# A change to a kernel

A Trainium2 kernel in raw Bass for eight cores. Each change is traced through the code before it is run; then its result is given, and at the end why.

## The inputs

From the reference program:

~~~python
D_MODEL = 1024
BATCH = 8
SEQ = 2048
DEPTH = 1
PLE_DIM = 256
D_FF = 2816
CONV_CH = 512
CONV_K = 3
SSM_WIDTH = 512
SSM_GROUP = 16
SSM_GROUPS = SSM_WIDTH // SSM_GROUP
SSM_STATE = 64
ALPHA = (2.0 * DEPTH) ** 0.25
BETA = (8.0 * DEPTH) ** -0.25
LN_EPS = 1e-5
IN_COLS = 3 * CONV_CH + SSM_WIDTH + 2 * D_MODEL
def setup_inputs(seed: int = 0) -> dict:
    key = jax.random.key(seed)
    ks = jax.random.split(key, 40)
    f32 = jnp.float32
    nrm = lambda k, shape, s: (jax.random.normal(k, shape, f32) * s)
    L = DEPTH
    def gain(k):
        return 1.0 + nrm(k, (L, D_MODEL), 0.01)
    def bias(k, n=D_MODEL):
        return nrm(k, (L, n), 0.01)
    n_idx = jnp.arange(SSM_STATE, dtype=f32)
    lam_re = -0.5 + nrm(ks[20], (L, SSM_GROUPS, SSM_STATE), 0.01)
    lam_im = math.pi * n_idx[None, None, :] + nrm(ks[21], (L, SSM_GROUPS, SSM_STATE), 0.01)
    log_step = jax.random.uniform(ks[22], (L, SSM_GROUPS), f32,
                                  math.log(0.001), math.log(0.1))
    return {
        "x": jax.random.normal(ks[0], (BATCH, SEQ, D_MODEL), f32),
        "p": jax.random.normal(ks[1], (DEPTH, BATCH, SEQ, PLE_DIM), f32),
        "ffn1_w_in": nrm(ks[2], (L, D_MODEL, 2 * D_FF), D_MODEL ** -0.5),
        "ffn1_w_out": nrm(ks[3], (L, D_FF, D_MODEL), BETA * D_FF ** -0.5),
        "ln1_g": gain(ks[4]),
        "ln1_b": bias(ks[5]),
        "mix_w_in": nrm(ks[6], (L, D_MODEL, IN_COLS), D_MODEL ** -0.5),
        "conv_w": nrm(ks[7], (L, CONV_K, CONV_CH), CONV_K ** -0.5),
        "conv_b": bias(ks[8], CONV_CH),
        "conv_w_out": nrm(ks[9], (L, CONV_CH, D_MODEL), BETA * CONV_CH ** -0.5),
        "ssm_lam_re": lam_re,
        "ssm_lam_im": lam_im,
        "ssm_log_step": log_step,
        "ssm_b_re": nrm(ks[23], (L, SSM_GROUPS, SSM_STATE, SSM_GROUP), (2.0 * SSM_GROUP) ** -0.5),
        "ssm_b_im": nrm(ks[24], (L, SSM_GROUPS, SSM_STATE, SSM_GROUP), (2.0 * SSM_GROUP) ** -0.5),
        "ssm_c_re": nrm(ks[25], (L, SSM_GROUPS, SSM_GROUP, SSM_STATE), (2.0 * SSM_STATE) ** -0.5),
        "ssm_c_im": nrm(ks[26], (L, SSM_GROUPS, SSM_GROUP, SSM_STATE), (2.0 * SSM_STATE) ** -0.5),
        "ssm_d": nrm(ks[27], (L, SSM_GROUPS, SSM_GROUP), 1.0),
        "ssm_w_glu": nrm(ks[28], (L, SSM_WIDTH, 2 * D_MODEL), BETA * SSM_WIDTH ** -0.5),
        "mix_w_out": nrm(ks[29], (L, D_MODEL, D_MODEL), BETA * D_MODEL ** -0.5),
        "ln2_g": gain(ks[10]),
        "ln2_b": bias(ks[11]),
        "ffn2_w_in": nrm(ks[12], (L, D_MODEL, 2 * D_FF), D_MODEL ** -0.5),
        "ffn2_w_out": nrm(ks[13], (L, D_FF, D_MODEL), BETA * D_FF ** -0.5),
        "ln3_g": gain(ks[14]),
        "ln3_b": bias(ks[15]),
        "ple_w_in": nrm(ks[16], (L, PLE_DIM, D_MODEL), BETA * PLE_DIM ** -0.5),
        "ple_w_gate": nrm(ks[17], (L, D_MODEL, D_MODEL), D_MODEL ** -0.5),
        "ln4_g": gain(ks[18]),
        "ln4_b": bias(ks[19]),
    }
~~~

## The kernel

This version passes the check below. Parts that the changes do not touch are left out, as marked.

~~~python
import math
from contextlib import ExitStack
import numpy as np
import concourse.bass as bass
import concourse.mybir as mybir
from concourse.bass_utils import run_bass_kernel_spmd
F32 = mybir.dt.float32
BF16 = mybir.dt.bfloat16
U8 = mybir.dt.uint8
AF = mybir.ActivationFunctionType
ALU = mybir.AluOpType
D = 1024
SEQ = 2048
DFF = 2816
NF = DFF // 128
NJ = NF // 2
PLE = 256
ALPHA = 2.0 ** 0.25
EPS = 1e-5
NCORES = 8
PT_AFTER = (31, 32, 33, 34)
TP_AFTER = (35, 37, 39, 41)
NM = 6
MIX_UNITS = [(ft, th) for ft in range(8) for th in range(2)]
WCH = [(0, 6), (6, 12), (12, 17), (17, 22)]
KB = 1024
def chunk_of(k):
    return [i for i, (a, b) in enumerate(WCH) if a <= k < b][0]
def mixer_order():
    def cc(ct):
        return [("cc", ct, th) for th in range(2)]
    def cb(ct):
        return [("cb", ct, th) for th in range(2)]
    gc = [("gc", ft, th) for ft in range(NM) for th in range(2)]
    out = [("su", s) for s in range(8)] + cc(0) + [("ut", q) for q in range(4)]
    out += cc(1) + cb(0) + [("e", 0)] + cc(2) + cb(1) + [("e", 1)] + cc(3) + cb(2) + [("e", 2)] + cb(3) + [("e", 3)]
    out += gc[:9] + [("y", 0), gc[9], ("y", 1), ("y", 2), gc[10], ("y", 3), ("st", 0), ("st", 1), gc[11]]
    out += [("st", 2), ("st", 3)]
    for ft, th in MIX_UNITS:
        if ft >= NM:
            out.append(("gc", ft, th))
        out += [("gs", ft, th), ("ga", ft, th)]
    return out
def psum_order():
    out = []
    for m in range(2):
        for st in range(2):
            for j in range(NJ):
                for f in (2 * j, 2 * j + 1):
                    for th in range(2):
                        out.append(("f", m, st, f, th))
                        if m == 0 and st == 0 and 2 * f + th in PT_AFTER:
                            out.append(("pt", PT_AFTER.index(2 * f + th)))
                        if m == 0 and st == 0 and 2 * f + th in TP_AFTER:
                            out.append(("tp", TP_AFTER.index(2 * f + th)))
            for s in range(9):
                if s < 8:
                    out.append(("o", m, st, s))
                if s > 0:
                    out.append(("t", m, 1 + 2 * st, s - 1))
            if st == 0:
                out += [(k[0], m) + k[1:] for k in mixer_order()]
                for s in range(10):
                    if s < 8:
                        out.append(("mo", m, s))
                    if s > 1:
                        out.append(("t", m, 2, s - 2))
        out += [("pg", m, 0)]
        for s in range(8):
            out += [("pg", m, s + 1)] * (s < 7) + [("pe", m, s)]
    return out
PSN = {k: i for i, k in enumerate(psum_order())}
def weight_order():
    out = []
    for m in range(2):
        for st in range(2):
            out += [("f", m, st, j) for j in range(NJ)]
            if st == 0:
                out += [("su", m), ("cc", m, 0), ("cb", m), ("cc", m, 1)] + [("gc", m, q) for q in range(3)]
                out += [("gs", m, q) for q in range(3)] + [("gc", m, 3), ("gs", m, 3)]
        out += [("pg", m, hf) for hf in range(2)]
    return out
WKEYS = weight_order()
WN = {k: i for i, k in enumerate(WKEYS)}
def last_use_of_weights(key):
# ... lines 86 to 97 left out
    return ("pg", key[1], 7)
def tile_no(m, ln, s):
    return (m * 4 + ln) * 8 + s
def build_program():
    nc = bass.Bass("TRN2", target_bir_lowering=False)
    es = ExitStack()
    def din(name, shape):
        return nc.dram_tensor(name, list(shape), F32, kind="ExternalInput").ap()
# ... lines 106 to 109 left out
    wo_d = [din("ffn%d_w_out" % i, (128, NF, D)) for i in (1, 2)]
    lng_d = [din("ln%d_g" % i, (1, D)) for i in range(1, 5)]
    lnb_d = [din("ln%d_b" % i, (1, D)) for i in range(1, 5)]
    mcc_d = din("mix_w_cc_ch", (2, 128, 4096))
    msu_d = din("mix_w_su", (128, 4096))
# ... lines 115 to 124 left out
    cs_d = nc.dram_tensor("phasors", [128, 2, 16, 128], F32).ap()
    out_d = nc.dram_tensor("out", [SEQ, D], F32, kind="ExternalOutput").ap()
    OFF = {}
    cur = 0
    for name, nbytes in (("X", 32 * KB), ("XT", 16 * KB), ("GB", 8 * KB), ("R1", 44 * KB), ("R2", 44 * KB),
                         ("R3", 24 * KB), ("S5C", 24 * KB), ("MISC", 16000)):
        OFF[name] = cur
        cur += nbytes
    arena = es.enter_context(nc.sbuf_tensor("arena", [128, cur], U8))
    def view(off, dtype, shape):
        n = 1
        for s in shape:
            n *= s
        a = arena[:, off:off + n * (4 if dtype == F32 else 2)].bitcast(dtype)
        if len(shape) == 1:
            return a
        names = " ".join("d%d" % i for i in range(len(shape)))
        kw = {"d%d" % i: shape[i] for i in range(len(shape) - 1)}
        return a.rearrange("p (%s) -> p %s" % (names, names), **kw)
    mo = OFF["MISC"]
    def misc(shape, dtype=F32):
        nonlocal mo
        n = 1
        for s in shape:
            n *= s
        v = view(mo, dtype, shape)
        mo = (mo + n * (4 if dtype == F32 else 2) + 63) // 64 * 64
        return v
    R1o, R2o = OFF["R1"], OFF["R2"]
    X = view(OFF["X"], F32, [8, 1024])
    XT = view(OFF["XT"], BF16, [8, 1024])
    GB = view(OFF["GB"], F32, [2, 1024])
    H = view(R1o, BF16, [NF, 1024])
    WOUT = view(R2o, BF16, [NF, 1024])
    WS = [view(OFF["R3"] + 8 * KB * i, BF16, [4096]) for i in range(3)]
    WS8 = [w.rearrange("p (k c) -> p k c", k=8) for w in WS]
    TOEP = view(OFF["S5C"], BF16, [32, 128])
    PT = view(OFF["S5C"] + 8 * KB, BF16, [32, 2, 64])
    QB = view(OFF["S5C"] + 16 * KB, BF16, [16, 2, 128])
    CSP = view(OFF["S5C"], F32, [2, 16, 129])
    IDF = misc([128])
    IDB = misc([128], BF16)
    XBo = mo
    MASK4 = misc([512])
    PWR = misc([2, 16, 8])
    mo = max(mo, XBo + 4 * KB)
    XB = [view(XBo + 2 * KB * i, BF16, [1024]) for i in range(2)]
    CW = misc([4, 4])
    VH = misc([2, 4, 2])
    SC = misc([16, 2])
    RHO = misc([16])
    P128 = misc([2, 16])
    CT = misc([2, 16, 2])
    DSK = misc([32])
    LNS = [misc([6]) for _ in range(2)]
    HALFPI = misc([1])
    ZZ1o = mo
    SM = misc([22, 16])
    PW = misc([2, 16, 9])
    mo = ZZ1o + 4160
    TO = mo
    TMPA = [misc([512]) for _ in range(2)]
# ... lines 187 to 189 left out
    MHALF = misc([1])
    assert mo <= OFF["MISC"] + 16000
    GBs = view(OFF["GB"], F32, [6, 16, 16])
    PN = view(OFF["X"], F32, [16, 2, 128])
    QN = view(OFF["X"] + 16 * KB, F32, [16, 2, 128])
    PNB = view(OFF["X"] + 16 * KB, BF16, [16, 2, 128])
    TMASK = view(OFF["X"] + 24 * KB, F32, [2, 4, 128])
    TA = view(R2o, F32, [16, 128])
    (LR, LI, LS, DT, AA, TH, MAG, ZR, ZI, T1, T2, T3, T4,
     AR, DEN, WR, WI, ER, NI, IR, II) = [SM[:, i, :] for i in range(21)]
    CS = view(R1o, F32, [2, 16, 128])
    SU4 = view(R1o + 16 * KB, BF16, [32, 8, 16])
    UT = view(R1o + 24 * KB, BF16, [32, 128])
    V = view(R1o + 32 * KB, F32, [16, 2, 128])
    TR = [view(R1o + 48 * KB + 4 * KB * i, F32, [4, 2, 128]) for i in range(2)]
    SBF = view(R1o + 56 * KB, BF16, [16, 2, 128])
    CBZ = view(R1o + 64 * KB, BF16, [4, 1024])
    VV = [view(R1o + 72 * KB + 5 * KB * i, F32, [10, 128]) for i in range(2)]
    ZZ = [view(R1o + 82 * KB, F32, [8, 128]), view(ZZ1o, F32, [8, 128])]
    M1 = [view(R1o + o * KB, F32, [1024]) for o in (16, 20, 72, 76, 80, 84)]
    WMO = view(R1o, BF16, [8, 1024])
    MT = [view(R1o + 24 * KB + 4 * KB * i, F32, [2, 512]) for i in range(2)]
    MG = view(R1o + 32 * KB, BF16, [8, 1024])
    STM = view(R1o + 48 * KB, BF16, [8, 512])
    ST_ = view(R1o + 56 * KB, BF16, [4, 1024])
    WPI = view(R1o + 24 * KB, BF16, [2, 1024])
    PTT = view(R1o + 8 * KB, BF16, [2, 1024])
    EEp = [view(R1o + 12 * KB + 4 * KB * i, F32, [1024]) for i in range(2)]
    T0 = view(TO, F32, [1024])
    T_LN = [[T0, T0], [T0, view(R1o + 16 * KB, F32, [1024])], [T0, T0],
            [view(R1o + 20 * KB, F32, [1024]), view(R1o + 28 * KB, F32, [1024])]]
    PSALL = es.enter_context(nc.psum_tensor("psall", [128, 4096], F32))
    def bank(key, h=0):
        b = 2 * (PSN[key] % 4) + h
        return PSALL[:, 512 * b:512 * b + 512]
    def pair(key):
        b = 2 * (PSN[key] % 4)
        return PSALL[:, 512 * b:512 * b + 1024]
    def sem(name):
        return es.enter_context(nc.semaphore(name))
    s_full = sem("psum_full")
    s_free = [sem("psum_free%d" % i) for i in range(4)]
    s_x = [sem("x_loaded%d" % i) for i in range(8)]
# ... lines 233 to 242 left out
    s_cs = [sem("phasors_stored"), sem("phasors_loaded")]
    s_pw = sem("scratch_free")
    s_const = sem("constants")
    s_idf = sem("masks")
    s_v = sem("dve_steps")
    s_a = sem("act_steps")
    s_sq = sem("square_done")
    s_var = sem("variance_done")
    s_z4 = sem("ple_sum_done")
    s_rstd = sem("rstd_done")
    s_y = sem("ln_done")
    s_xb = sem("xb_cast")
    s_ptan = sem("pro_act")
    s_ptdv = sem("pro_dve")
    s_tm = sem("mixer_tmp")
    s_sbf = sem("sbf_done")
    s_silu = sem("silu_done")
    s_sig = sem("sigmoid_done")
    s_conv = sem("conv_done")
    s_z0 = sem("conv_first_term")
    def full(eng, key):
        eng.wait_ge(s_full, PSN[key] + 1)
    def free(ins, key):
        ins.then_inc(s_free[PSN[key] % 4], 1)
    def wait_freed(eng, key):
        eng.wait_ge(s_free[PSN[key] % 4], PSN[key] // 4 + 1)
    x_v = x_d.rearrange("(m c s) d -> m c s d", m=2, s=8)
    o_v = out_d.rearrange("(m c s) d -> m c s d", m=2, s=8)
    def sp_program(sp):
# ... lines 272 to 280 left out
        for m in range(2):
            for ln in range(4):
                if ln == 1:
                    if m == 0:
                        sp.wait_ge(s_cs[0], 16)
                    full(sp, ("o", m, 0, 7))
                    sp.dma_start(out=CS, in_=cs_d).then_inc(s_cs[1], 16)
                if m > 0 or ln > 0:
                    sp.wait_ge(s_y, tile_no(m, ln, 0))
                sp.dma_start(out=GB[:, 0, :], in_=lng_d[ln][0].partition_broadcast(128)).then_inc(s_gb, 16)
                sp.dma_start(out=GB[:, 1, :], in_=lnb_d[ln][0].partition_broadcast(128)).then_inc(s_gb, 16)
            for s in range(8):
                sp.wait_ge(s_y, tile_no(m, 3, s) + 1)
                sp.dma_start(out=o_v[m, :, s, :], in_=X[:, s, :]).then_inc(s_out[s], 16)
                if m == 0:
# ... lines 296 to 299 left out
    def pool_program(pool):
# ... lines 301 to 306 left out
        def slot_of(key):
            n = WN[key]
            if n >= 3:
                full(pool, last_use_of_weights(WKEYS[n - 3]))
            return n % 3
        def load(key, src):
            i = slot_of(key)
            n = 3072 if key[0] == "gc" else 4096
            pool.dma_start(out=WS[i][:, 0:n], in_=src).then_inc(s_ws[i], 16)
        def load_wout(st, ci):
            a, b = WCH[ci]
            pool.dma_start(out=WOUT[:, a:b, :], in_=wo_d[st][:, a:b, :]).then_inc(s_wo[ci], 16)
        def load_xt(m, th):
            pool.dma_start(out=XT[:, :, th * 512:(th + 1) * 512],
                           in_=xt_d[m, th].rearrange("p (k c) -> p k c", k=8)).then_inc(s_xt[th], 16)
        def rstd(m, ln, s):
            n = tile_no(m, ln, s)
            st = LNS[n % 2]
            pool.wait_ge(s_var, n + 1)
            pool.tensor_tensor(st[:, 5:6], st[:, 3:4], MHALF, ALU.pow).then_inc(s_rstd, 1)
# ... lines 327 to 331 left out
        for m in range(2):
            for st in range(2):
                for j in range(NJ):
                    if j + 3 < NJ:
                        load(("f", m, st, j + 3), wi_d[st][j + 3])
                    if j % 2 == 0 and j < 8:
                        if j == 0 and st == 0 and m == 1:
                            full(pool, ("o", 0, 1, 7))
                        if j == 0 and st == 1:
                            full(pool, ("mo", m, 7))
                        ci = j // 2 if m + st > 0 else (1, 2, 3, 0)[j // 2]
                        if m + st == 0 and ci == 0:
                            pool.wait_ge(s_ptdv, 2)
                        load_wout(st, ci)
# ... lines 346 to 374 left out
            for s in range(8):
                if m == 0 and s % 4 == 3:
                    full(pool, ("pg", 0, s))
                    load_xt(1, s // 4)
                if m == 0 and s == 7:
                    for j in (1, 2):
                        load(("f", 1, 0, j), wi_d[0][j])
                rstd(m, 3, s)
    def pe_program(pe):
        order = iter(psum_order())
        def take(key):
            assert next(order) == key, key
            n = PSN[key]
            if n >= 4:
                pe.wait_ge(s_free[n % 4], n // 4)
        def weights(key):
            i = WN[key] % 3
            pe.wait_ge(s_ws[i], 16 * (WN[key] // 3 + 1))
            return i
        def transposes(m, ln, s):
            key = ("t", m, ln, s)
            n = tile_no(m, ln - 1, s)
            pe.wait_ge(s_xb, 24 * m + 8 * (ln - 1) + s + 1)
            take(key)
            psb = bank(key).bitcast(BF16)
            for k in range(8):
                ins = pe.transpose(psb[:, k * 128:(k + 1) * 128], XB[n % 2][:, k * 128:(k + 1) * 128], IDB)
            ins.then_inc(s_full, 1)
        def ffn(m, st):
            for j in range(NJ):
                w = WS8[weights(("f", m, st, j))]
                for fl in range(2):
                    for th in range(2):
                        key = ("f", m, st, 2 * j + fl, th)
                        if j == 0 and fl == 0 and st == 0:
                            pe.wait_ge(s_xt[th], 16 * (m + 1))
                        if j == 0 and fl == 0 and st == 1:
                            for i in range(4):
                                wait_freed(pe, ("t", m, 2, 4 * th + i))
                        take(key)
                        for h in range(2):
                            for k in range(8):
                                ins = pe.matmul(bank(key, h), lhsT=w[:, k, 256 * h + fl * 128:256 * h + fl * 128 + 128],
                                                rhs=XT[:, k, th * 512:(th + 1) * 512], start=k == 0, stop=k == 7)
                        ins.then_inc(s_full, 1)
                        u = 4 * j + 2 * fl + th
                        if m == 0 and st == 0 and u in PT_AFTER:
                            tables_pt(PT_AFTER.index(u))
                        if m == 0 and st == 0 and u in TP_AFTER:
                            tables_tp(TP_AFTER.index(u))
            for s in range(9):
                if s < 8:
                    key = ("o", m, st, s)
                    take(key)
                    for h in range(2):
                        for k in range(NF):
                            if s % 4 == 0 and h == 0:
                                wait_freed(pe, ("f", m, st, k, s // 4))
                            if s == 0 and h == 0 and k in (0, 6, 12, 17):
                                pe.wait_ge(s_wo[chunk_of(k)], 16 * (2 * m + st + 1))
                            ins = pe.matmul(bank(key, h), lhsT=H[:, k, s * 128:(s + 1) * 128],
                                            rhs=WOUT[:, k, h * 512:(h + 1) * 512], start=k == 0, stop=k == NF - 1)
                    ins.then_inc(s_full, 1)
                if s > 0:
                    transposes(m, 1 + 2 * st, s - 1)
        def tables_pt(q):
            if q == 0:
                pe.wait_ge(s_ptdv, 1)
            take(("pt", q))
            for i in range(8):
                gp, ri = 4 * q + i // 2, i % 2
                ins = pe.transpose(pair(("pt", q))[:, i * 128:(i + 1) * 128], PN[:, gp, ri, :], IDF)
            ins.then_inc(s_full, 1)
        def tables_tp(q):
            if q == 0:
                pe.wait_ge(s_ptan, 5)
            take(("tp", q))
            for par in range(2):
                sl = slice(par * 64, (par + 1) * 64)
                for gpl in range(4):
                    gp = 4 * q + gpl
                    for ri in range(2):
                        ins = pe.matmul(bank(("tp", q), par)[:, gpl * 128:(gpl + 1) * 128], lhsT=PNB[sl, gp, ri, :],
                                        rhs=QB[sl, gp, ri, :], start=ri == 0, stop=ri == 1)
            ins.then_inc(s_full, 1)
        def mixer(m):
            for key in mixer_order():
                kind, full_key = key[0], (key[0], m) + key[1:]
                b0, b1 = bank(full_key, 0), bank(full_key, 1)
                if kind == "su":
                    s = key[1]
                    w = WS8[weights(("su", m))]
                    wait_freed(pe, ("t", m, 1, s))
                    take(full_key)
                    for k in range(8):
                        ins = pe.matmul(b0, lhsT=XT[:, k, s * 128:(s + 1) * 128], rhs=w[:, k, :],
                                        start=k == 0, stop=k == 7)
                elif kind == "cc":
                    ct, th = key[1:]
                    w = WS8[weights(("cc", m, ct // 2))]
                    take(full_key)
                    for h in range(2):
                        c0 = 256 * h + (ct % 2) * 128
                        for k in range(8):
                            ins = pe.matmul(bank(full_key, h), lhsT=w[:, k, c0:c0 + 128],
                                            rhs=XT[:, k, th * 512:(th + 1) * 512], start=k == 0, stop=k == 7)
                elif kind == "cb":
                    ct, th = key[1:]
                    w = WS8[weights(("cb", m))]
                    take(full_key)
                    for k in range(8):
                        ins = pe.matmul(b0, lhsT=w[:, k, ct * 128:(ct + 1) * 128],
                                        rhs=XT[:, k, th * 512:(th + 1) * 512], start=k == 0, stop=k == 7)
                elif kind == "ut":
                    q = key[1]
                    if q == 0:
                        for s in range(4, 8):
                            wait_freed(pe, ("su", m, s))
                    take(full_key)
                    psb = b0.bitcast(BF16)
                    for gl in range(8):
                        ins = pe.transpose(psb[:, gl * 128:(gl + 1) * 128],
                                           SU4[:, 8 * q + gl, :, :].rearrange("p s j -> p (s j)"), IDB)
                elif kind == "e":
                    q = key[1]
                    wait_freed(pe, ("ut", m, q))
                    take(full_key)
                    for gpl in range(4):
                        for par in range(2):
# ... lines 504 to 508 left out
                elif kind == "gc":
# ... lines 510 to 513 left out
                    wco = w[:, 1024:1536].rearrange("p (k c) -> p k c", k=4)
                    if ft == 0 and th == 0:
                        for i in range(4):
                            wait_freed(pe, ("cb", m, 2 + i // 2, i % 2))
                    take(full_key)
                    for k in range(8):
                        pe.matmul(b0, lhsT=wgc[:, k, :], rhs=XT[:, k, hs], start=k == 0, stop=k == 7)
                    for k in range(4):
                        ins = pe.matmul(b1, lhsT=wco[:, k, :], rhs=CBZ[:, k, hs], start=k == 0, stop=k == 3)
                elif kind == "y":
                    q = key[1]
                    pe.wait_ge(s_sbf, 4 * m + q + 1)
                    take(full_key)
                    for par in range(2):
                        sl = slice(par * 64, (par + 1) * 64)
                        for gpl in range(4):
                            gp = 4 * q + gpl
                            g = 2 * gp + par
                            o = bank(full_key, par)[:, gpl * 128:(gpl + 1) * 128]
                            pe.matmul(o, lhsT=UT[:, g, :], rhs=TOEP[:, g, :], start=True, stop=False)
                            for ri in range(2):
                                ins = pe.matmul(o, lhsT=SBF[sl, gp, ri, :], rhs=QB[sl, gp, ri, :],
                                                start=False, stop=ri == 1)
                elif kind == "st":
                    kt = key[1]
                    wait_freed(pe, ("y", m, kt))
                    take(full_key)
                    psb = b0.bitcast(BF16)
                    for t in range(8):
                        ins = pe.transpose(psb[:, t * 128:(t + 1) * 128], STM[:, t, kt * 128:(kt + 1) * 128], IDB)
                elif kind == "gs":
                    ft, th = key[1:]
# ... lines 546 to 549 left out
                    wgb = w[:, 1536:2048].rearrange("p (k c) -> p k c", k=4)
                    take(full_key)
                    for k in range(8):
                        pe.matmul(b0, lhsT=wgs[:, k, :], rhs=XT[:, k, hs], start=k == 0, stop=k == 7)
                    if ft == 0 and th == 0:
                        for kt in range(4):
                            wait_freed(pe, ("st", m, kt))
                    for k in range(4):
                        ins = pe.matmul(b1, lhsT=wgb[:, k, :], rhs=ST_[:, k, hs], start=k == 0, stop=k == 3)
                else:
                    take(full_key)
                    for k in range(4):
                        ins = pe.matmul(b0, lhsT=wga[:, k, :], rhs=ST_[:, k, hs], start=k == 0, stop=k == 3)
                ins.then_inc(s_full, 1)
            pe.wait_ge(s_wmo, 16 * (m + 1))
            for s in range(10):
                if s < 8:
                    key = ("mo", m, s)
                    if s % 4 == 0:
                        pe.wait_ge(s_tm, 16 * m + 15 + s // 4)
                    take(key)
                    for h in range(2):
                        for k in range(8):
                            ins = pe.matmul(bank(key, h), lhsT=MG[:, k, s * 128:(s + 1) * 128],
                                            rhs=WMO[:, k, h * 512:(h + 1) * 512], start=k == 0, stop=k == 7)
                    ins.then_inc(s_full, 1)
                if s > 1:
                    transposes(m, 2, s - 2)
        def ple(m):
            sl = [weights(("pg", m, 0)), weights(("pg", m, 1))]
            def gate(s):
                wait_freed(pe, ("t", m, 3, s))
                key = ("pg", m, s)
                take(key)
                for hf in range(2):
                    for k in range(8):
                        ins = pe.matmul(bank(key, hf), lhsT=XT[:, k, s * 128:(s + 1) * 128],
                                        rhs=WS8[sl[hf]][:, k, :], start=k == 0, stop=k == 7)
                ins.then_inc(s_full, 1)
            gate(0)
            for s in range(8):
                if s < 7:
                    gate(s + 1)
                if s == 0:
                    pe.wait_ge(s_p, 16 * (m + 1))
                    pe.wait_ge(s_wpi, 16 * (m + 1))
                key = ("pe", m, s)
                take(key)
                for hf in range(2):
                    for kt in range(2):
                        ins = pe.matmul(bank(key, hf), lhsT=PTT[:, kt, s * 128:(s + 1) * 128],
                                        rhs=WPI[:, kt, hf * 512:(hf + 1) * 512], start=kt == 0, stop=kt == 1)
                ins.then_inc(s_full, 1)
        pe.wait_ge(s_idf, 2)
        pe.wait_ge(s_const, 2)
        for m in range(2):
            ffn(m, 0)
            mixer(m)
            ffn(m, 1)
            ple(m)
    def act_program(act):
        def evac_t(m, ln, s):
            key = ("t", m, ln, s)
            full(act, key)
            free(act.activation(out=XT[:, :, s * 128:(s + 1) * 128],
                                in_=bank(key).bitcast(BF16).rearrange("p (a b) -> p a b", a=8), func=AF.Copy), key)
        def square(m, l, s, src_key):
            n = tile_no(m, l, s)
            if src_key is None:
                act.wait_ge(s_z4, 8 * m + s + 1)
            else:
                wait_freed(act, src_key)
            if s >= 2 and l < 3:
                full(act, ("t", m, l + 1, s - 2))
            act.activation(out=XB[n % 2], in_=X[:, s, :], func=AF.Square, accum_out=LNS[n % 2][:, 4:5]).then_inc(s_sq, 1)
        def cast(m, l, s):
            n = tile_no(m, l, s)
            act.wait_ge(s_y, n + 1)
            act.activation(out=XB[n % 2], in_=X[:, s, :], func=AF.Copy).then_inc(s_xb, 1)
        def tables_pt(q):
            key = ("pt", q)
            full(act, key)
            if q == 0:
                act.wait_ge(s_cs[0], 16)
            for i in range(4):
                gp = 4 * q + i
                ins = act.activation(out=PT[:, 2 * gp:2 * gp + 2, :, :],
                                     in_=pair(key)[:, i * 256:(i + 1) * 256].rearrange(
                                         "p (ri par n) -> p par ri n", ri=2, par=2), func=AF.Copy)
            free(ins, key)
        def tables_cast(i):
            if i < 2:
                act.wait_ge(s_ptdv, 2)
                act.activation(out=QB[:, 8 * i:8 * i + 8], in_=QN[:, 8 * i:8 * i + 8], func=AF.Copy).then_inc(s_ptan, 1)
            else:
                act.wait_ge(s_ptan, 4)
                for h in range(2):
                    ins = act.activation(out=PNB[:, 8 * h:8 * h + 8], in_=PN[:, 8 * h:8 * h + 8], func=AF.Copy)
                ins.then_inc(s_ptan, 1)
        def ffn(m, st):
            for f in range(NF):
                for th in range(2):
                    u = 2 * f + th
                    if m == 0 and st == 0 and u == 1:
                        act.wait_ge(s_par, 16)
                        act.activation(out=DT, in_=LS, func=AF.Exp).then_inc(s_ptan, 1)
                    if m == 0 and st == 0 and u == 2:
                        act.wait_ge(s_v, 2)
                        act.activation(out=MAG, in_=AA, func=AF.Exp)
                        act.activation(out=RHO, in_=AA, func=AF.Exp, scale=8.0)
                        act.activation(out=ER, in_=AA, func=AF.Exp, scale=-8.0)
                        act.activation(out=ZI, in_=TH, func=AF.Sin, scale=1.0 / 32)
                        act.activation(out=ZR, in_=TH, func=AF.Sin, scale=1.0 / 32, bias=HALFPI).then_inc(s_ptan, 1)
                    key = ("f", m, st, f, th)
                    full(act, key)
                    if u >= 2:
                        wait_freed(act, ("f", m, st, (u - 2) // 2, th))
                    act.activation(out=TMPA[u % 2], in_=bank(key, 0), func=AF.Silu).then_inc(s_silu, 1)
                    if m == 0 and st == 0 and u in PT_AFTER:
                        tables_pt(PT_AFTER.index(u))
                        if u - PT_AFTER[0] < 3:
                            tables_cast(u - PT_AFTER[0])
            for s in range(8):
                square(m, 2 * st, s, ("o", m, st, s))
                if s > 0:
                    evac_t(m, 1 + 2 * st, s - 1)
                cast(m, 2 * st, s)
            evac_t(m, 1 + 2 * st, 7)
        def mixer(m):
            for key in mixer_order():
                kind, full_key = key[0], (key[0], m) + key[1:]
                b0, b1 = bank(full_key, 0), bank(full_key, 1)
                if kind == "su":
                    full(act, full_key)
                    free(act.activation(out=SU4[:, :, key[1], :], in_=b0.rearrange("p (g j) -> p g j", g=32),
                                        func=AF.Copy), full_key)
                elif kind == "cc":
                    ct, th = key[1:]
                    u = 2 * ct + th
                    full(act, full_key)
                    if u >= 2:
                        wait_freed(act, ("cc", m, ct - 1, th))
                    act.activation(out=TMPA[th], in_=b1, func=AF.Copy).then_inc(s_silu, 1)
                    if th == 1:
                        wait_freed(act, ("cc", m, ct, 0))
                        wait_freed(act, ("cc", m, ct, 1))
                        if ct >= 2:
                            wait_freed(act, ("cb", m, ct - 2, 0))
                            wait_freed(act, ("cb", m, ct - 2, 1))
                        if m == 0 and ct == 0:
                            act.wait_ge(s_bc, 48)
                        v = VV[ct % 2]
                        act.activation(out=v[:, 0:2, 1:128], in_=v[:, 8:10, 0:127], func=AF.Copy)
                        act.activation(out=v[:, 0:2, 0], in_=VH[:, m, ct, :], func=AF.Copy)
                        if m == 0:
                            act.activation(out=VH[:, 1, ct, :], in_=v[:, 8:10, 127], func=AF.Copy).then_inc(s_a, 1)
                            act.wait_ge(s_a, ct + 1)
                        act.activation(out=ZZ[ct % 2], in_=v[:, 2:10, :], func=AF.Identity,
                                       bias=CW[:, ct, 3:4], scale=CW[:, ct, 2:3]).then_inc(s_z0, 1)
                elif kind == "ut":
                    q = key[1]
                    full(act, full_key)
                    free(act.activation(out=UT[:, 8 * q:8 * q + 8, :].rearrange("p a b -> p (a b)"),
                                        in_=b0.bitcast(BF16), func=AF.Copy), full_key)
                elif kind == "gc":
                    ft, th = key[1:]
# ... lines 716 to 720 left out
                    else:
                        act.wait_ge(s_tm, 16 * m + 2 * ft + th - 1)
                    act.activation(out=TMPA[th], in_=b0, func=AF.Tanh, scale=0.5).then_inc(s_sig, 1)
                elif kind == "y":
                    q = key[1]
# ... lines 726 to 728 left out
                    for par in range(2):
                        ins = act.activation(
                            out=STM[:, :, 128 * q:128 * q + 128].rearrange("p t (g two i) -> p two g t i", two=2, i=16)[:, par],
                            in_=bank(full_key, par).rearrange("p (g t i) -> p g t i", g=4, t=8),
                            func=AF.Gelu_apprx_tanh)
                    free(ins, full_key)
                elif kind == "st" and key[1] % 2 == 0:
                    full(act, full_key)
                    if key[1] == 0:
                        full(act, ("y", m, 3))
                    free(act.activation(out=ST_[:, key[1], :], in_=b0.bitcast(BF16), func=AF.Copy), full_key)
                elif kind == "gs":
                    u = 2 * key[1] + key[2]
                    full(act, full_key)
                    if u >= 2:
                        act.wait_ge(s_tm, 16 * m + u - 1)
                    free(act.activation(out=MT[u % 2], in_=pair(full_key).rearrange("p (a b) -> p a b", a=2),
                                        func=AF.Tanh, scale=0.5), full_key)
            for s in range(8):
                square(m, 1, s, ("mo", m, s))
                if s > 1:
                    evac_t(m, 2, s - 2)
                if s > 0:
                    cast(m, 1, s - 1)
            cast(m, 1, 7)
            evac_t(m, 2, 6)
            evac_t(m, 2, 7)
        def ple(m):
            def gate(s):
                key = ("pg", m, s)
                full(act, key)
                if s >= 2:
                    act.wait_ge(s_z4, 8 * m + s - 1)
                free(act.activation(out=EEp[s % 2], in_=pair(key), func=AF.Sigmoid), key)
            gate(0)
            for s in range(8):
                if s < 7:
                    gate(s + 1)
                square(m, 3, s, None)
# ... lines 768 to 773 left out
    def dve_program(dve):
        nv = 0
        def chain(ins):
            nonlocal nv
            ins.then_inc(s_v, 1)
            nv += 1
            dve.wait_ge(s_v, nv)
        def tt(o, a, b, op):
            chain(dve.tensor_tensor(o, a, b, op))
        def ts(o, a, s1, s2, op0, op1=None):
            if s2 is None:
                chain(dve.tensor_scalar(o, a, s1, None, op0))
            else:
                chain(dve.tensor_scalar(o, a, s1, s2, op0, op1))
        def cp(o, a):
            chain(dve.tensor_copy(o, a))
        def ln_sum(m, l, s, src, src_key, scal, eps):
            n = tile_no(m, l, s)
            st = LNS[n % 2]
            t = T_LN[l][s % 2]
# ... lines 794 to 802 left out
            else:
                free(ins, src_key)
                wait_freed(dve, src_key)
            ts(st[:, 1:2], st[:, 0:1], -1.0 / 1024, None, ALU.mult)
# ... lines 807 to 815 left out
        def ln_out(m, l, s):
            n = tile_no(m, l, s)
            dve.wait_ge(s_rstd, n + 1)
            dve.scalar_tensor_tensor(out=X[:, s, :], in0=T_LN[l][s % 2], scalar=LNS[n % 2][:, 5:6], in1=GB[:, 1, :],
                                     op0=ALU.mult, op1=ALU.add).then_inc(s_y, 1)
        def prologue():
# ... lines 822 to 826 left out
            def square(n):
                for _ in range(n):
                    tt(T1, ZR, ZR, ALU.mult)
                    tt(T2, ZI, ZI, ALU.mult)
                    tt(T3, ZR, ZI, ALU.mult)
                    tt(ZR, T1, T2, ALU.subtract)
                    ts(ZI, T3, 2.0, None, ALU.mult)
            def unit_length():
                tt(T1, ZR, ZR, ALU.mult)
                tt(T2, ZI, ZI, ALU.mult)
                tt(T1, T1, T2, ALU.add)
                ts(T1, T1, -0.5, 1.5, ALU.mult, ALU.add)
                tt(ZR, ZR, T1, ALU.mult)
                tt(ZI, ZI, T1, ALU.mult)
            def cmul(orr, oi, ar, ai, br, bi, t1, t2):
                tt(orr, ar, br, ALU.mult)
                tt(t1, ai, bi, ALU.mult)
                tt(orr, orr, t1, ALU.subtract)
                tt(oi, ar, bi, ALU.mult)
                tt(t2, ai, br, ALU.mult)
                tt(oi, oi, t2, ALU.add)
            def doubling(tab, n, t):
                br = tab[:, 0, :, n:n + 1].broadcast_to([128, 16, n])
                bi = tab[:, 1, :, n:n + 1].broadcast_to([128, 16, n])
                cmul(tab[:, 0, :, n + 1:2 * n + 1], tab[:, 1, :, n + 1:2 * n + 1],
                     tab[:, 0, :, 1:n + 1], tab[:, 1, :, 1:n + 1], br, bi, t, t)
# ... lines 853 to 909 left out
            def wide(x):
                return x.unsqueeze(2).broadcast_to([128, 16, 16])
# ... lines 912 to 915 left out
            def v4(ap):
                return ap.rearrange("p g (s j) -> p g s j", s=8)
            def pw_b(pw, ri):
                return pw[:, ri, :, :].unsqueeze(3).broadcast_to([128, 16, 8, 16])
            def bc_b(x):
                return x.unsqueeze(2).broadcast_to([128, 16, 8, 16])
# ... lines 922 to 924 left out
            PWQ = PW[:, :, :, 1:9]
# ... lines 926 to 951 left out
        def tables_tp(q):
            key = ("tp", q)
            full(dve, key)
            msk = MASK4.rearrange("p (a b) -> p a b", a=4).unsqueeze(1).broadcast_to([128, 2, 4, 128])
            tt(TMASK, pair(key).rearrange("p (a b c) -> p a b c", a=2, b=4), msk, ALU.mult)
            for gpl in range(4):
                for par in range(2):
                    g = 2 * (4 * q + gpl) + par
                    ins = dve.scalar_tensor_tensor(out=TOEP[:, g, :], in0=IDF, scalar=DSK[:, g:g + 1],
                                                   in1=TMASK[:, par, gpl, :], op0=ALU.mult, op1=ALU.add)
            free(ins, key)
            wait_freed(dve, key)
        def ffn(m, st):
            steps = prologue() if m == 0 and st == 0 else iter(())
            for f in range(NF):
                for th in range(2):
                    u = 2 * f + th
                    key = ("f", m, st, f, th)
                    full(dve, key)
                    dve.wait_ge(s_silu, (2 * m + st) * 44 + 8 * (m + st) + u + 1)
                    free(dve.tensor_tensor(H[:, f, th * 512:(th + 1) * 512], TMPA[u % 2], bank(key, 1), ALU.mult), key)
                    next(steps, None)
                    if m == 0 and st == 0 and u == PT_AFTER[0] - 1:
                        assert next(steps, "end") == "end"
                    if m == 0 and st == 0 and u in TP_AFTER:
                        tables_tp(TP_AFTER.index(u))
            for s in range(8):
                ln_sum(m, 2 * st, s, pair(("o", m, st, s)), ("o", m, st, s), 2 * ALPHA, EPS4)
                ln_out(m, 2 * st, s)
        def rotate_in(m, q):
# ... lines 982 to 989 left out
            tt(TR[0], e, cr, ALU.mult)
            free(dve.tensor_tensor(TR[1], e, ci, ALU.mult), key)
            wait_freed(dve, key)
            tt(V[:, g4, 0, :], TR[0][:, :, 0, :], TR[1][:, :, 1, :], ALU.add)
# ... lines 994 to 999 left out
        def rotate_out(m, q):
            g4 = slice(4 * q, 4 * q + 4)
            cr = CS[:, 0, g4, 1:128].unsqueeze(2).broadcast_to([128, 4, 2, 127])
            ci = CS[:, 1, g4, 1:128].unsqueeze(2).broadcast_to([128, 4, 2, 127])
            v = V[:, g4, :, 0:127]
            t0, t1 = TR[0][:, :, :, 0:127], TR[1][:, :, :, 0:127]
            tt(t0, v, cr, ALU.mult)
            tt(t1, v, ci, ALU.mult)
            cp(SBF[:, g4, :, 0], SC[:, g4, :])
            tt(SBF[:, g4, 0, 1:128], t0[:, :, 0, :], t1[:, :, 1, :], ALU.subtract)
            dve.tensor_tensor(SBF[:, g4, 1, 1:128], t0[:, :, 1, :], t1[:, :, 0, :], ALU.add).then_inc(s_sbf, 1)
            dve.wait_ge(s_sbf, 4 * m + q + 1)
        def carry(m):
            last = V[:, :, :, 127]
            tt(CT[:, 0], last, P128[:, 0, :].unsqueeze(2).broadcast_to([128, 16, 2]), ALU.mult)
            tt(CT[:, 1], last, P128[:, 1, :].unsqueeze(2).broadcast_to([128, 16, 2]), ALU.mult)
            tt(SC[:, :, 0], CT[:, 0, :, 0], CT[:, 1, :, 1], ALU.subtract)
            tt(SC[:, :, 1], CT[:, 0, :, 1], CT[:, 1, :, 0], ALU.add)
        def conv(m, ct):
            v, z = VV[ct % 2], ZZ[ct % 2]
            for th in range(2):
                wait_freed(dve, ("cc", m, ct, th))
            dve.wait_ge(s_z0, 4 * m + ct + 1)
            for r, k in ((1, 1), (0, 0)):
                chain(dve.scalar_tensor_tensor(out=z, in0=v[:, r:r + 8, :], scalar=CW[:, ct, k:k + 1], in1=z,
                                               op0=ALU.mult, op1=ALU.add))
        def mixer(m):
            for key in mixer_order():
                kind, full_key = key[0], (key[0], m) + key[1:]
                b0, b1 = bank(full_key, 0), bank(full_key, 1)
                if kind == "cc":
                    ct, th = key[1:]
                    full(dve, full_key)
                    dve.wait_ge(s_silu, (2 * m + 1) * 44 + 8 * m + 2 * ct + th + 1)
                    free(dve.tensor_tensor(VV[ct % 2][:, 2 + 4 * th:6 + 4 * th, :], b0.rearrange("p (a b) -> p a b", a=4),
                                           TMPA[th].rearrange("p (a b) -> p a b", a=4), ALU.mult), full_key)
                elif kind == "e":
                    rotate_in(m, key[1])
                elif kind == "cb":
                    ct, th = key[1:]
                    if ct == 0 and th == 0:
                        conv(m, 0)
                    full(dve, full_key)
                    free(dve.tensor_tensor(CBZ[:, ct, th * 512:(th + 1) * 512], b0,
                                           ZZ[ct % 2][:, 4 * th:4 * th + 4, :].rearrange("p a b -> p (a b)"), ALU.mult), full_key)
                    if th == 1 and ct < 3:
                        conv(m, ct + 1)
                elif kind == "gc":
                    ft, th = key[1:]
                    full(dve, full_key)
                    dve.wait_ge(s_sig, 16 * m + 2 * ft + th + 1)
                    if ft < NM:
                        o = M1[ft][:, th * 512:(th + 1) * 512]
                    else:
                        o = TMPA[th]
                    free(dve.scalar_tensor_tensor(out=o, in0=TMPA[th], scalar=1.0, in1=b1, op0=ALU.add, op1=ALU.mult),
                         full_key)
                    if ft < 4 and th == 1:
                        rotate_out(m, ft)
                    if ft == 3 and th == 1:
                        carry(m)
                elif kind == "st" and key[1] % 2 == 1:
                    full(dve, full_key)
                    if key[1] == 1:
                        full(dve, ("y", m, 3))
                    free(dve.tensor_copy(ST_[:, key[1], :], b0.bitcast(BF16)), full_key)
                elif kind == "ga":
                    ft, th = key[1:]
                    t2, t3 = MT[(2 * ft + th) % 2][:, 0, :], MT[(2 * ft + th) % 2][:, 1, :]
                    wait_freed(dve, ("gs", m, ft, th))
                    full(dve, full_key)
                    free(dve.scalar_tensor_tensor(out=t3, in0=t3, scalar=1.0, in1=b0, op0=ALU.add, op1=ALU.mult), full_key)
                    wait_freed(dve, full_key)
                    chain(dve.scalar_tensor_tensor(out=t2, in0=t2, scalar=1.0, in1=t3, op0=ALU.add, op1=ALU.mult))
                    m1 = M1[ft][:, th * 512:(th + 1) * 512] if ft < NM else TMPA[th]
                    wait_freed(dve, ("gc", m, ft, th))
                    dve.scalar_tensor_tensor(out=MG[:, ft, th * 512:(th + 1) * 512], in0=m1, scalar=2.0, in1=t2,
                                             op0=ALU.mult, op1=ALU.add).then_inc(s_tm, 1)
            for s in range(8):
                ln_sum(m, 1, s, pair(("mo", m, s)), ("mo", m, s), 4 * ALPHA, EPS16)
                if s > 0:
                    ln_out(m, 1, s - 1)
            ln_out(m, 1, 7)
        def ple(m):
            for s in range(8):
                key = ("pe", m, s)
                full(dve, key)
                wait_freed(dve, ("pg", m, s))
                free(dve.tensor_tensor(EEp[s % 2], pair(key), EEp[s % 2], ALU.mult), key)
                wait_freed(dve, key)
                ln_sum(m, 3, s, EEp[s % 2], None, ALPHA, EPS1)
                if s > 0:
                    ln_out(m, 3, s - 1)
            ln_out(m, 3, 7)
# ... lines 1094 to 1102 left out
        dve.wait_ge(s_idf, 2)
        dve.tensor_copy(IDB, IDF).then_inc(s_const, 1)
        for m in range(2):
            ffn(m, 0)
# ... lines 1107 to 1116 left out
_NC_CACHE = {}
def kernel(**inputs):
# ... lines 1119 to 1123 left out
    def rows(a):
        return a.reshape(-1, 128, a.shape[1]).transpose(1, 0, 2)
    def flat(a, lead):
        return np.ascontiguousarray(a).reshape(a.shape[:lead] + (-1,))
    def by_state(a):
        return a.reshape((16, 2, 64) + a.shape[2:]).transpose((1, 2, 0) + tuple(range(3, a.ndim + 1))).reshape(
            (128, 16) + a.shape[2:])
# ... lines 1131 to 1142 left out
    def per_ft(parts, q):
        return np.concatenate([flat(a[:, :, c0 + 128 * ft:c0 + 128 * ft + 128], 1) for ft in (2 * q, 2 * q + 1)
                               for a, c0 in parts], axis=1)
# ... lines 1146 to 1154 left out
    shared["ssm_d"] = np.ascontiguousarray(np.tile(f["ssm_d"].T, (8, 1)))
# ... lines 1156 to 1169 left out
~~~

## The check

Each version is built for the chip and then run in the instruction-level simulator with its race detector on. The run must end, and the outputs must be finite and agree with the reference within bounds. A version can fail by a data race, a semaphore race, a deadlock, NaN or inf, wrong values, a read of memory that it has not written, or a refusal by the build. The simulator fills memory that was never written with NaN and refuses most reads of bytes that still belong to an earlier tile.

## Change 1, to the kernel above

~~~diff
--- before.py
+++ after.py
@@ -53,18 +53,10 @@
                             out.append(("pt", PT_AFTER.index(2 * f + th)))
                         if m == 0 and st == 0 and 2 * f + th in TP_AFTER:
                             out.append(("tp", TP_AFTER.index(2 * f + th)))
-            for s in range(9):
-                if s < 8:
-                    out.append(("o", m, st, s))
-                if s > 0:
-                    out.append(("t", m, 1 + 2 * st, s - 1))
+            out += [("o", m, st, s) for s in range(8)]
             if st == 0:
                 out += [(k[0], m) + k[1:] for k in mixer_order()]
-                for s in range(10):
-                    if s < 8:
-                        out.append(("mo", m, s))
-                    if s > 1:
-                        out.append(("t", m, 2, s - 2))
+                out += [("mo", m, s) for s in range(8)]
         out += [("pg", m, 0)]
         for s in range(8):
             out += [("pg", m, s + 1)] * (s < 7) + [("pe", m, s)]
@@ -252,6 +244,7 @@
     s_rstd = sem("rstd_done")
     s_y = sem("ln_done")
     s_xb = sem("xb_cast")
+    s_tt = [sem("tile_transposed%d" % i) for i in range(8)]
     s_ptan = sem("pro_act")
     s_ptdv = sem("pro_dve")
     s_tm = sem("mixer_tmp")
@@ -391,15 +384,8 @@
             i = WN[key] % 3
             pe.wait_ge(s_ws[i], 16 * (WN[key] // 3 + 1))
             return i
-        def transposes(m, ln, s):
-            key = ("t", m, ln, s)
-            n = tile_no(m, ln - 1, s)
-            pe.wait_ge(s_xb, 24 * m + 8 * (ln - 1) + s + 1)
-            take(key)
-            psb = bank(key).bitcast(BF16)
-            for k in range(8):
-                ins = pe.transpose(psb[:, k * 128:(k + 1) * 128], XB[n % 2][:, k * 128:(k + 1) * 128], IDB)
-            ins.then_inc(s_full, 1)
+        def transposed(m, ln, s):
+            pe.wait_ge(s_tt[s], 16 * (3 * m + ln))
         def ffn(m, st):
             for j in range(NJ):
                 w = WS8[weights(("f", m, st, j))]
@@ -410,7 +396,7 @@
                             pe.wait_ge(s_xt[th], 16 * (m + 1))
                         if j == 0 and fl == 0 and st == 1:
                             for i in range(4):
-                                wait_freed(pe, ("t", m, 2, 4 * th + i))
+                                transposed(m, 2, 4 * th + i)
                         take(key)
                         for h in range(2):
                             for k in range(8):
@@ -422,7 +408,7 @@
                             tables_pt(PT_AFTER.index(u))
                         if m == 0 and st == 0 and u in TP_AFTER:
                             tables_tp(TP_AFTER.index(u))
-            for s in range(9):
+            for s in range(8):
                 if s < 8:
                     key = ("o", m, st, s)
                     take(key)
@@ -435,8 +421,6 @@
                             ins = pe.matmul(bank(key, h), lhsT=H[:, k, s * 128:(s + 1) * 128],
                                             rhs=WOUT[:, k, h * 512:(h + 1) * 512], start=k == 0, stop=k == NF - 1)
                     ins.then_inc(s_full, 1)
-                if s > 0:
-                    transposes(m, 1 + 2 * st, s - 1)
         def tables_pt(q):
             if q == 0:
                 pe.wait_ge(s_ptdv, 1)
@@ -464,7 +448,7 @@
                 if kind == "su":
                     s = key[1]
                     w = WS8[weights(("su", m))]
-                    wait_freed(pe, ("t", m, 1, s))
+                    transposed(m, 1, s)
                     take(full_key)
                     for k in range(8):
                         ins = pe.matmul(b0, lhsT=XT[:, k, s * 128:(s + 1) * 128], rhs=w[:, k, :],
@@ -562,7 +546,7 @@
                         ins = pe.matmul(b0, lhsT=wga[:, k, :], rhs=ST_[:, k, hs], start=k == 0, stop=k == 3)
                 ins.then_inc(s_full, 1)
             pe.wait_ge(s_wmo, 16 * (m + 1))
-            for s in range(10):
+            for s in range(8):
                 if s < 8:
                     key = ("mo", m, s)
                     if s % 4 == 0:
@@ -573,12 +557,10 @@
                             ins = pe.matmul(bank(key, h), lhsT=MG[:, k, s * 128:(s + 1) * 128],
                                             rhs=WMO[:, k, h * 512:(h + 1) * 512], start=k == 0, stop=k == 7)
                     ins.then_inc(s_full, 1)
-                if s > 1:
-                    transposes(m, 2, s - 2)
         def ple(m):
             sl = [weights(("pg", m, 0)), weights(("pg", m, 1))]
             def gate(s):
-                wait_freed(pe, ("t", m, 3, s))
+                transposed(m, 3, s)
                 key = ("pg", m, s)
                 take(key)
                 for hf in range(2):
@@ -608,11 +590,6 @@
             ffn(m, 1)
             ple(m)
     def act_program(act):
-        def evac_t(m, ln, s):
-            key = ("t", m, ln, s)
-            full(act, key)
-            free(act.activation(out=XT[:, :, s * 128:(s + 1) * 128],
-                                in_=bank(key).bitcast(BF16).rearrange("p (a b) -> p a b", a=8), func=AF.Copy), key)
         def square(m, l, s, src_key):
             n = tile_no(m, l, s)
             if src_key is None:
@@ -620,12 +597,16 @@
             else:
                 wait_freed(act, src_key)
             if s >= 2 and l < 3:
-                full(act, ("t", m, l + 1, s - 2))
+                act.wait_ge(s_tt[s - 2], 16 * (3 * m + l + 1))
+            if s < 2 and l > 0:
+                act.wait_ge(s_tt[s + 6], 16 * (3 * m + l))
             act.activation(out=XB[n % 2], in_=X[:, s, :], func=AF.Square, accum_out=LNS[n % 2][:, 4:5]).then_inc(s_sq, 1)
         def cast(m, l, s):
             n = tile_no(m, l, s)
             act.wait_ge(s_y, n + 1)
             act.activation(out=XB[n % 2], in_=X[:, s, :], func=AF.Copy).then_inc(s_xb, 1)
+            act.wait_ge(s_xb, 24 * m + 8 * l + s + 1)
+            act.dma_start_transpose(out=XT[:, :, s * 128:(s + 1) * 128], in_=XB[n % 2]).then_inc(s_tt[s], 16)
         def tables_pt(q):
             key = ("pt", q)
             full(act, key)
@@ -671,10 +652,7 @@
                             tables_cast(u - PT_AFTER[0])
             for s in range(8):
                 square(m, 2 * st, s, ("o", m, st, s))
-                if s > 0:
-                    evac_t(m, 1 + 2 * st, s - 1)
                 cast(m, 2 * st, s)
-            evac_t(m, 1 + 2 * st, 7)
         def mixer(m):
             for key in mixer_order():
                 kind, full_key = key[0], (key[0], m) + key[1:]
@@ -746,13 +724,9 @@
                                         func=AF.Tanh, scale=0.5), full_key)
             for s in range(8):
                 square(m, 1, s, ("mo", m, s))
-                if s > 1:
-                    evac_t(m, 2, s - 2)
                 if s > 0:
                     cast(m, 1, s - 1)
             cast(m, 1, 7)
-            evac_t(m, 2, 6)
-            evac_t(m, 2, 7)
         def ple(m):
             def gate(s):
                 key = ("pg", m, s)
~~~

### Trace

1. The diff, in order.
 - `psum_order` loses all `("t", ...)` keys; every later `PSN` shifts.
 - Eight semaphores `s_tt[0..7]` are added.
 - PE `transposes` goes; `transposed(m, ln, s)` waits for `s_tt[s] >= 16 * (3m + ln)`.
 - PE waits at `f` (st 1), `su` and `gate` become `transposed`; the `o` and `mo` loops run 8 trips.
 - ACT loses `evac_t` and its calls.
 - `square` waits on `s_tt[s - 2]` or `s_tt[s + 6]` instead of `full` of a transpose key.
 - `cast` waits on its own `s_xb`, then issues `dma_start_transpose` from XB to XT.

2. Does PE still issue in `psum_order`, as `assert next(order) == key` requires? PE `ffn` emits the f keys with pt and tp inside, then o0 to o7. `mixer` emits its list, then mo0 to mo7. `ple` emits pg0, then pg1, pe0, and so on to pe7. The list has the same sequence. Printed users of `("t", ...)` are all gone; the omitted parts of `pool_program` and others cannot be checked for one.

3. Do the shifted numbers break the free counts? Key n waits for `s_free[n % 4] >= n // 4`, and its consumer raises that to `n // 4 + 1`. With n = 0..3 there is no wait; n = 4 needs 1 on slot 0, raised by key 0. Each remaining key has one `free`. Since key n+4 is issued only after key n is freed, no different increment can meet the wait. A key's pair is banks 2(n%4) and 2(n%4)+1, so the pair split between ACT and DVE within a key does not depend on n.

4. Can the o or mo phases now block? Formerly o7 sat behind o5, with transposes between. Now o7 needs o3 freed, which DVE does in `ln_sum`; this requires tiles 0 to 2 to pass `ln_out`, hence `rstd` from Pool. That asks less of the earlier engines than the old spacing did. `mo` loosens likewise. ACT's `square(m, 1, s)` waits for the transpose of tile s-2, whose cast was called at trip s-1: at s = 2, cast 0 ran at trip 1. In `ffn`, cast s-2 ran two trips back. No cycle appears.

5. The counts of `s_tt`. Each s receives 16 per cast: l = 0, 1, 2 for each m, so 16, 32, 48 in m = 0 and 64, 80, 96 in m = 1. `transposed(0, 1, s)` asks 16, `transposed(0, 3, s)` 48, `transposed(1, 2, s)` 80: these match. Could two transposes in flight share one s_tt? Between layers 0 and 1 of tile s, PE waits for `s_tt[s]` at `su`, then mo fills, DVE raises `s_y`, and ACT's cast waits on that. Layer 1 to 2 goes through the f wait, and layer 2 to the next m through `gate`. The increments are ordered, and each full 16 is awaited; the Trainium skill's DMA page says only the full 16 means that the data has landed. Separate semaphores per tile keep neighbouring DMAs from filling each other's count.

6. Is XB complete before the DMA reads it? The cast increments `s_xb`, and ACT waits for `24 * m + 8 * l + s + 1`: for m = 0, l = 0, s = 0 that is 1; for m = 1, l = 2, s = 7 it is 24 + 16 + 8 = 48. There are 24 casts per m, in that order. The issue therefore follows completion of the cast.

7. Can XB be overwritten while the DMA still reads? Slot n % 2 equals s % 2. The first writer after transpose s-2 is `square(s)`, which waits for `s_tt[s - 2] >= 16 * (3m + l + 1)`, exactly that transpose. For s = 0, l = 1, m = 0 it waits `s_tt[6] >= 16`, the layer 0 tile 6; s = 1 takes tile 7. At l = 3, s = 0 and 1 wait for 48 on tiles 6 and 7; later squares at l = 3 follow no transpose. At m = 1, l = 0, s = 0 there is no wait, but the last DMA on that slot was awaited at m = 0, l = 3. In `mixer`, `square(s)` comes before `cast(s - 1)`, yet those use opposite slots. The accesses are covered.

8. Removing `evac_t` drops the PE ordering that protected XT from being overwritten. What replaces it? For l = 0, cast waits `s_y`, which follows DVE's consumption of the o tile; `s_full` counts PE completions in order, so all f matmuls reading XT are done. For l = 1, mo follows every gc and gs matmul. For l = 2, o of st 1 follows f of st 1. Pool's `load_xt(1, th)` waits for pg 3 or pg 7, after PE has waited for those tiles' transposes and read them. In m = 1, PE waits `s_xt` before f, so the later DMA writes follow that load.

9. Are readers of XT all behind the writer? `su` s waits for tile s for s = 0..7, and cc, gc, gs come later on PE. f of st 1 waits tiles 0 to 3 at th = 0 and 4 to 7 at th = 1 on its first column, before any use of each half. `gate(s)` waits for its own tile.

10. Did removed ACT waits guard other buffers? T0 shares bytes with TMPA. ACT's next TMPA write after an ffn phase comes after `cast(m, 2 * st, 7)`, whose `s_y` wait means DVE finished with T0. H bytes reused by SU4 are written only after su is full, behind every o matmul. MG and WMO give way to H after f of st 1 is full, behind mo.

11. Is the operand legal? XB is [128, 1024] bf16; XT's slice is [128, 8, 128] bf16, with rows k*128+p of the transposed tile landing at [p, k, :]. That is the old result: block k transposed to `XT[:, k, ...]`. Source partitions 128, a multiple of 16; 2-byte dtype; SBUF destination; slice offset 256·s bytes and 64-aligned XB meet 32 bytes. The DMA page limits plain transposes to SP or ACT, and ACT issues these. Its warning about two transposing streams finds only one stream in the printed code. The exact shape rule of `dma_start_transpose` is not printed, which leaves some doubt.

12. Weighing: the riskiest new access is the DMA read of XB against the next `square`; `act.wait_ge(s_tt[s - 2], ...)` and its `s + 6` companion close it. XT's overwrite is closed by the `s_y` chain. What remains is an unseen line naming a transpose key, or a shape demand of the transpose builder. No traced step fails, so a pass is the likely result.

Verdict before the run: it passes the check (chance of passing: 77 in 100).

### Result

The version passed the check. It also gave the right result on a Trainium2 chip.

## Why change 1 passed

A near version failed with a data race:

~~~text
RaceCondition: Single-core race (core 0)
WRITE(arena) without proper synchronization with prior op READ(arena) that updates tile_transposed6 to 48, but this WRITE only waited on tile_transposed6 >= 32. The prior op is SDMA packets on HWDGE queue of Activation (qActDynamicHW) engines 0,1,2,3,4,5,6,7,8,9,10,11,12,13,14,15 (#22 on engine 0).
Prior Instruction I-8746 : ACT DmaTransposeAnt out=[dt.bfloat16@arena_set+17152:[[106304, 128], [1024, 8], [1, 128]]] in=[dt.bfloat16@arena_set+98688:[[106304, 128], [1, 1024]]] tile_src_rows=16 tile_src_cols=128  update:S[tile_transposed6]+=16
[cut]
~~~

From that version to this one:

~~~diff
--- before.py
+++ after.py
@@ -599,4 +599,6 @@
             if s >= 2 and l < 3:
                 act.wait_ge(s_tt[s - 2], 16 * (3 * m + l + 1))
+            if s < 2 and l > 0:
+                act.wait_ge(s_tt[s + 6], 16 * (3 * m + l))
             act.activation(out=XB[n % 2], in_=X[:, s, :], func=AF.Square, accum_out=LNS[n % 2][:, 4:5]).then_inc(s_sq, 1)
         def cast(m, l, s):
~~~

The weakest place is XB. The transpose is an asynchronous DMA that reads `XB[n % 2]`, while ACT goes on to a later `square`, which rewrites that slot. The DMA page supplies the rule: of a DMA's semaphore values, only the full count means that all its data has landed.

For `s >= 2` and `l < 3`, `act.wait_ge(s_tt[s - 2], 16 * (3 * m + l + 1))` covers it. Across a layer boundary the slot was last read by tiles 6 and 7, and the two added lines wait for those.

The near version lacked them. Its message names an ACT transpose reading element 98688. MISC starts at byte 196608, and IDF (512) and IDB (256) put `XB[0]` at byte 197376, which is that element. Output element 17152 is XT's 16384 + 6·128, so the source is tile 6. The count 48 = 16·3 is m = 0, l = 2.

The message as printed does not name the writer. In the printed code the first write of `XB[0]` after that transpose is `square(0, 3, 0, None)`, and for it the added wait asks exactly 48 on tile 6. In the near version that call waits for `s_z4`, which needs gates 0 and 1 and not tile 6. The 32 it had seen fits PE's earlier `transposed(m, 2, 4 * th + i)`.

At l = 1 and 2, PE's waits on tiles 6 and 7 already precede the square, so the added wait is decisive at l = 3.

The trace in hindsight. Step 7 decided it: "s = 0 and 1 wait for 48 on tiles 6 and 7" is exactly the count in the near message for tile 6, and 16·(3·0 + 3) = 48 recounts. Step 12 named the same access as the riskiest and pointed to the two waits that close it.

The shape doubt in step 11 is settled: the build took the transpose, whose printed form is 128 partitions to `[1024, 8], [1, 128]`, and the chip result was right. Step 2 left open an unseen user of a transpose key; the pass settles that. The DMA-to-DMA and XT orders of steps 5, 8 and 9 rest on printed waits.

To carry over. When an on-engine copy is replaced by a DMA that reads a rotating buffer, check that each next writer of a slot waits for that DMA's full count, itself or behind another engine's wait for it, including the first tiles of the following layer, where the last reader was a tile of the layer before.
